# A change to a kernel

A Trainium2 kernel in raw Bass. Each change is traced through the code before it is run; then its result is given, and at the end why.

## The inputs

From the reference program:

~~~python
D_MODEL = 1024
BATCH = 1
SEQ = 1024
DEPTH = 1
DEC_BATCH = 1
DEC_SEQ = 32
PAST_LEN = 128
CHUNK = 64
Q_BLOCK = 128
T_BLOCK = 256
N_MEM = 256
EPS = 1e-6
NEG_INF = -1e30
MLA_HEADS = 8
MLA_Q_LORA = 384
MLA_KV_LORA = 256
MLA_NOPE = 64
MLA_ROPE = 32
MLA_V = 64
ROPE_THETA = 10000.0
MLA_SCALE = (MLA_NOPE + MLA_ROPE) ** -0.5
DIFF_HEADS = 8
DIFF_DH = 32
DIFF_V = 2 * DIFF_DH
DIFF_SCALE = DIFF_DH ** -0.5
MEM_HEADS = 4
MEM_DH = 128
MEM_SCALE = MEM_DH ** -0.5
PEER_HEADS = 8
PEER_NKEYS = 128
PEER_EXPERTS = PEER_NKEYS * PEER_NKEYS
PEER_DKEY = 256
PEER_HALF = PEER_DKEY // 2
PEER_TOPK = 16
BR_A = MLA_HEADS * MLA_V
BR_B = DIFF_HEADS * DIFF_V
BR_M = MEM_HEADS * MEM_DH
IN_SIZES = (MLA_Q_LORA, MLA_KV_LORA, MLA_ROPE, DIFF_HEADS * 2 * DIFF_DH, DIFF_HEADS * 2 * DIFF_DH, BR_B, BR_M)
IN_WIDTH = MLA_Q_LORA + MLA_KV_LORA + MLA_ROPE + 3 * DIFF_HEADS * 2 * DIFF_DH + BR_M
kernel_name = "streaming_hybrid_mla_diffattn_peer_step"
~~~

The reference program's inputs, by name, type and shape:

~~~text
x_prompt: float32 [1, 1024, 1024]
x_sample: float32 [1, 32, 1024]
cache_mla_ckv: float32 [1, 1, 128, 256]
cache_mla_krope: float32 [1, 1, 128, 32]
cache_diff_k: float32 [1, 1, 128, 8, 64]
cache_diff_v: float32 [1, 1, 128, 8, 64]
cache_mem_k: float32 [1, 1, 256, 4, 128]
cache_mem_v: float32 [1, 1, 256, 4, 128]
mem_prompt: float32 [1, 256, 1024]
norm_mix: float32 [1, 1024]
w_in: float32 [1, 1024, 2720]
mla_q_norm: float32 [1, 384]
w_uq: float32 [1, 384, 768]
mla_kv_norm: float32 [1, 256]
w_uk: float32 [1, 256, 512]
w_uv: float32 [1, 256, 512]
diff_lq1: float32 [1, 32]
diff_lk1: float32 [1, 32]
diff_lq2: float32 [1, 32]
diff_lk2: float32 [1, 32]
diff_subln: float32 [1, 64]
norm_mem: float32 [1, 1024]
w_mem_kv: float32 [1, 1024, 1024]
w_br_a: float32 [1, 512, 1024]
w_br_b: float32 [1, 512, 1024]
w_br_m: float32 [1, 512, 1024]
w_gate: float32 [1, 1024, 3072]
b_gate: float32 [1, 3072]
w_o: float32 [1, 1024, 1024]
norm_ffn: float32 [1, 1024]
peer_wq: float32 [1, 1024, 2048]
peer_subkeys: float32 [1, 8, 2, 128, 128]
peer_u: float32 [1, 16384, 1024]
peer_v: float32 [1, 16384, 1024]
norm_final: float32 [1024]
~~~

## The kernel

This version passes the check below. Parts that the changes do not touch are left out, as marked.

~~~python
from contextlib import ExitStack
import numpy as np
import concourse.bass as bass
from concourse import mybir
F32 = mybir.dt.float32
I32 = mybir.dt.int32
U32 = mybir.dt.uint32
ALU = mybir.AluOpType
ACT = mybir.ActivationFunctionType
AX = mybir.AxisListType.X
P = 128
D = 1024
DC = D // P
SEQ, DEC, PAST = 1024, 32, 128
TOK = SEQ + DEC
TILES = -(-TOK // P)
# ... lines 17 to 22 left out
HEADS = 8
NOPE, ROPE, VD = 64, 32, 64
QK = NOPE + ROPE
Q_LORA, KV_LORA = 384, 256
BR = 512
DDH = 32
MEM_HEADS, MDH = 4, 128
MLA_SCALE = QK ** -0.5
DIFF_SCALE = DDH ** -0.5
# ... lines 32 to 38 stand in the diff
IN_W = Z_CUTS[-1]
def until(eng, sem, value, passed):
    eng.wait_ge(sem, value)
    if not isinstance(value, int):
        eng.sem_inc(passed, 1)
# ... lines 44 to 48 left out
def tools(nc, ctx, tag):
    sems = []
    ctx.callback(clear, nc, sems)
    def sb(name, shape, dt=F32):
        return ctx.enter_context(nc.sbuf_tensor(f"{tag}_{name}", shape, dt))
    def psum(name, shape):
        return ctx.enter_context(nc.psum_tensor(f"{tag}_{name}", shape, F32))
    def sem(name):
# ... lines 57 to 72 stand in the diff
    pool.affine_select(out=ident[:, :], in_=ident[:, :], compare_op=ALU.not_equal, fill=1.0, base=0,
                       pattern=[[-1, P]], channel_multiplier=1).then_inc(made, 1)
def project_inputs(nc, a, s):
    MMS, TURNS = 10, 11
    with ExitStack() as ctx:
        sb, psum, sem = tools(nc, ctx, "A")
# ... lines 79 to 133 left out
        def _(sp):
            for w, name in ((g_mix, "norm_mix"), (g_q, "mla_q_norm"), (g_kv, "mla_kv_norm")):
                sp.dma_start(w[:, :], a[name].to_broadcast(list(w.shape))).then_inc(gains, 16)
            w_view = a["w_in"].rearrange("(c p) n -> p c n", p=P)
            for i, (lo, hi) in enumerate(Z_COLS):
                sp.dma_start(w_in[:, :, lo:hi], w_view[:, :, lo:hi]).then_inc(w_z[i], 16)
# ... lines 140 to 169 left out
            sp.wait_ge(v_out, 16 * TILES)
            sp.wait_ge(kv_out, 32 * TILES)
            for i in range(2):
                sp.wait_ge(h_out[i], 16 * ((TILES + 1 - i) // 2))
                sp.wait_ge(d_out[i], 32 * ((TILES + 1 - i) // 2))
            for q in t_out.values():
                sp.wait_ge(q, 16 * TILES)
        @block.tensor
        def _(pe):
            def turn(n, bank, blocks, top):
# ... lines 180 to 183 left out
                last.then_inc(turned, 1)
            def product(n, bank, lhs, w, lo, hi):
# ... lines 186 to 190 left out
                last.then_inc(mm_done, 1)
# ... lines 192 to 371 left out
def cached_and_memory_keys(nc, a, s):
    with ExitStack() as ctx:
# ... lines 374 to 429 left out
        def _(pe):
            count = {"turn": 0, "mm": 0}
            def turn(blocks, top=P):
# ... lines 433 to 437 left out
                last.then_inc(turned, 1)
                count["turn"] += 1
            def product(lhs, w, lo):
# ... lines 441 to 446 left out
                last.then_inc(mm_done, 1)
# ... lines 448 to 522 left out
KEY_TILES = SEQ // P
SAMPLE_KEYS = PAST + DEC
LAM_INIT = 0.8 - 0.6
PAIRS = HEADS // 2
ALIBI_STEP = 2.0 ** (-8.0 * 2 / HEADS)
class Span:
    def __init__(self, tiles, groups):
        self.tiles = tiles
        self.lo = tiles[0] * P
        self.hi = min(TOK, (tiles[-1] + 1) * P)
        self.n = self.hi - self.lo
        self.groups = groups
        self.width = self.n // groups
# ... lines 536 to 543 stand in the diff
        for u in range(heads):
            for t in span.tiles:
                keys = MEM if kind == "mem" else (t + 1) * P if t < KEY_TILES else SAMPLE_KEYS
                jobs.append((kind, u, t, keys, slot, group))
# ... lines 548 to 554 stand in the diff
    JOBS = len(jobs)
    NT = len(span.tiles)
# ... lines 557 to 559 left out
    LAST = {k: max(i for i, j in enumerate(jobs) if j[0] == k) for k in ("mla", "diff", "mem")}
    WIDTH = {"mla": VD, "diff": VD, "mem": MDH}
    def done(g, per, n):
        return g * per + (per + n + 1)
    with ExitStack() as ctx:
        sb, psum, sem = tools(nc, ctx, tag)
# ... lines 566 to 594 left out
        steps, dist = shifted_s[0][:, :].bitcast(I32), probs[0]
        K_IN = 48 if span.sample else 16
# ... lines 597 to 602 left out
        mixed, turned, t_copied = sem("mixed"), sem("turned"), sem("t_copied")
# ... lines 604 to 619 stand in the diff
            for i, name in enumerate(("diff_lq1", "diff_lk1", "diff_lq2", "diff_lk2")):
                sp.dma_start(lam_in[:, i, :], a[name].to_broadcast([P, DDH])).then_inc(small_in, 16)
            sp.dma_start(subln[:, :], a["diff_subln"].to_broadcast([P, VD])).then_inc(small_in, 16)
            def tiles(src):
                return src.rearrange("(t p) n -> p t n", p=P)
            def load_keys(buf, top_row, src, c, signal):
                view = src.rearrange("c p n -> p c n")[:, bass.ds(c, 1), :]
                parts = [(0, 0, span.keys)] + [(SEQ, CACHE, PAST), (SEQ + PAST, SEQ, DEC)] * span.sample
                for lo, src_lo, n in parts:
                    sp.dma_start(buf[0:top_row, lo:lo + n].unsqueeze(1), view[:, :, src_lo:src_lo + n]).then_inc(signal, 16)
            def load_values(buf, rows, cache, g, signal):
                cols = bass.ds(g * P, P)
                sp.dma_start(buf[:, 0:span.keys // P, :], tiles(rows[0:span.keys, :])[:, :, cols]).then_inc(signal, 16)
                if span.sample:
# ... lines 634 to 640 stand in the diff
                    view = s["qT"].rearrange("c p n -> p c n")[:, bass.ds(g * 2 + u, 1), q_cols]
                    sp.dma_start(q_mla[u][0:QK, :].unsqueeze(1), view).then_inc(in_mla[u], 16)
                    load_keys(k_mla[u], QK, s["kT"], g * 2 + u, in_mla[u])
                until(sp, pv_done, done(g, JOBS, LAST["mla"] - JOBS), passed)
                load_values(v_mla, s["vm"], s["vm"][CACHE:CACHE + PAST, :], g, in_vmla)
                until(sp, pv_done, done(g, JOBS, LAST["diff"] - JOBS), passed)
                sp.dma_start(q_diff[:, :].unsqueeze(1), s["dqT"].rearrange("c p n -> p c n")[:, bass.ds(g, 1), q_cols]).then_inc(in_diff, 16)
                load_keys(k_diff, P, s["dkT"], g, in_diff)
                load_values(v_diff, s["dv"], a["cache_diff_v"], g, in_diff)
                until(sp, pv_done, done(g, JOBS, LAST["mem"] - JOBS), passed)
                sp.dma_start(q_mem[:, :].unsqueeze(1), s["mqT"].rearrange("c p n -> p c n")[:, bass.ds(g, 1), q_cols]).then_inc(in_mem, 16)
                for m, v in enumerate((s["mv"], a["cache_mem_v"])[0:MEMS]):
                    sp.dma_start(k_mem[:, m, :].unsqueeze(1), s["mkT"][m].rearrange("h p n -> p h n")[:, bass.ds(g, 1), :]).then_inc(in_mem, 16)
                    sp.dma_start(v_mem[:, m, :, :], tiles(v)[:, :, bass.ds(g * P, P)]).then_inc(in_mem, 16)
            loop(sp, loads)
        @block.gpsimd
        def _(pool):
# ... lines 658 to 666 stand in the diff
                if k < 2:
                    until(pe, exped, done(g, SLOTS, -1), passed)
                elif 2 * NT <= k - 2 < 6 * NT:
# ... lines 670 to 672 left out
            def scores(g, i):
                kind, u, t, keys, slot, _ = jobs[i]
                if t == span.tiles[0]:
                    per, signal = {"mla": (16 + K_IN, in_mla[u]), "diff": (16 + K_IN + K_IN, in_diff),
# ... lines 677 to 679 left out
                lo = 0 if t < KEY_TILES else SEQ
                for m in range(2 if kind == "diff" else 1):
                    free_slot(g, slot + m)
                    out = ps_s[(slot + m) % 2]
                    for c in range(0, keys, 512):
# ... lines 685 to 687 left out
                        elif kind == "diff":
                            part = slice(DDH * (2 * u + m), DDH * (2 * u + m + 1))
# ... lines 690 to 692 left out
                        last = pe.matmul(out[:, c:c + n], lhs, rhs, start=True, stop=True)
                    last.then_inc(scored, 1)
            def bank_free(g, n):
                until(pe, t_copied, done(g, TURNS, n - BANKS if n >= BANKS else -1), passed)
            def turn(g, i):
# ... lines 698 to 702 left out
                for n, c in enumerate(range(0, keys, BLOCKS * P)):
# ... lines 704 to 707 left out
                    last.then_inc(turned, 1)
            def weigh(g, i):
# ... lines 710 to 715 left out
                for b in range(blocks):
# ... lines 717 to 722 left out
                    last = pe.matmul(ps_o[i % BANKS][:, 0:WIDTH[kind]], pT[i % 2][0:w, b * P:(b + 1) * P], v,
                                     start=(b == 0), stop=(b == blocks - 1))
                last.then_inc(pv_done, 1)
            def turn_o(g):
                for n, kind in enumerate(("mla", "diff", "mem")):
# ... lines 728 to 731 left out
                    for c in range(O_GROUPS):
                        group = GROUPS + O_GROUPS * n + c
                        bank_free(g, group)
                        for b in range(BLOCKS * c, min(BLOCKS * c + BLOCKS, NT)):
                            last = pe.transpose(ps_t[group % BANKS][:, (b - BLOCKS * c) * P:(b - BLOCKS * c + 1) * P], o[kind][:, b, :], ident[:, :])
                        last.then_inc(turned, 1)
            pe.wait_ge(made, 2)
            pe.sem_inc(scored, SLOTS)
# ... lines 740 to 754 stand in the diff
                turn_o(g)
            loop(pe, pair)
        @block.scalar
        def _(act):
# ... lines 759 to 766 left out
            def copy(g, i):
                _, _, _, keys, _, group = jobs[i]
                until(act, pv_done, done(g, JOBS, i - 2 if i >= 2 else -1), passed)
                for n, c in enumerate(range(0, keys, BLOCKS * P)):
# ... lines 771 to 773 left out
                    if full:
                        last = act.activation(pT[i % 2][:, c:c + full], bank[:, 0:full], ACT.Copy)
                    if (keys - c) % P and keys - c < BLOCKS * P:
                        w = (keys - c) % P
                        last = act.activation(pT[i % 2][0:w, c + full:c + full + P], bank[0:w, full:full + P], ACT.Copy)
                    last.then_inc(t_copied, 1)
            act.wait_ge(iota_done, 1)
            act.activation(dist[:, :], steps, ACT.Abs).then_inc(dist_done, 1)
            act.wait_ge(lam_summed, 1)
            act.activation(lam_exp[:, :], lam_sum[:, :], ACT.Exp).then_inc(lam_exped, 1)
            act.sem_inc(exped, SLOTS)
            act.sem_inc(t_copied, TURNS)
# ... lines 786 to 803 stand in the diff
                        group = GROUPS + O_GROUPS * n + c
                        until(act, turned, done(g, TURNS, group), passed)
                        k = min(BLOCKS, NT - BLOCKS * c)
                        act.activation(oT[kind][:, BLOCKS * c:BLOCKS * c + k, :].rearrange("p t n -> p (t n)"),
                                       ps_t[group % BANKS][:, 0:k * P], ACT.Copy).then_inc(t_copied, 1)
                    until(act, t_copied, done(g, TURNS, group), passed)
                    view = s["oT"].rearrange("c p n -> p c n")[:, bass.ds(g + PAIRS * n, 1), span.lo:span.lo + NT * P]
                    act.dma_start(view, oT[kind][:, :, :].rearrange("p t n -> p (t n)").unsqueeze(1)).then_inc(oT_out, 16)
            loop(act, pair)
            act.wait_ge(oT_out, 48 * (PAIRS + 1))
        @block.vector
        def _(dve):
            def maximum(g, i):
# ... lines 817 to 819 left out
                if kind == "diff":
                    for m in range(2):
                        if m:
                            until(dve, scored, done(g, SLOTS, slot + 1), passed)
                        lo = D - P - t * P if t < KEY_TILES else D - P - PAST
# ... lines 825 to 862 left out
            def norm_o(g):
                until(dve, o_roots, g + 2, passed)
                dve.reciprocal(o_rs[:, :], o_root[:, :])
                dve.drain()
                n = 2 * NT
                dve.tensor_tensor(o_sq[:, :, :], heads_view, o_rs[:, :].unsqueeze(2).to_broadcast([P, n, VD]), ALU.mult)
                dve.drain()
                dve.tensor_tensor(heads_view, o_sq[:, :, :], g_o[:, :].unsqueeze(1).to_broadcast([P, n, VD]), ALU.mult).then_inc(o_normed, 1)
# ... lines 871 to 884 left out
            dve.sem_inc(shifted, 2 * MIXES)
            dve.sem_inc(maxed, JOBS)
            dve.sem_inc(mixed, MIXES)
            dve.sem_inc(o_taken, JOBS)
# ... lines 889 to 903 stand in the diff
                        square_o()
                        for u in range(2):
# ... lines 906 to 918 stand in the diff
    n_iter = DC // 2
    def done(g, n):
        return g * UNITS + (UNITS + n + 1)
    with ExitStack() as ctx:
        sb, psum, sem = tools(nc, ctx, tag)
        hT, oT = sb("hT", [P, DC, span.n]), sb("oT", [P, BRANCHES * 4, span.n])
# ... lines 925 to 928 left out
        part, acc = sb("part", [P, GROUP]), sb("acc", [P, GROUP])
# ... lines 930 to 935 left out
        block = ctx.enter_context(nc.Block())
        def loop(eng, body):
            if ex:
                for g in range(n_iter):
                    body(g)
            else:
# ... lines 942 to 949 stand in the diff
                e = bass.ds(g * (2 * P) + par * P, P)
                for b in range(BRANCHES):
                    w = a["w_gate"][:, b * D:(b + 1) * D].rearrange("(c p) n -> p c n", p=P)
                    sp.dma_start(w_gate[par][:, b, :, :], w[:, :, e]).then_inc(w_ready[par], 16)
                for b, name in enumerate(("w_br_a", "w_br_b", "w_br_m")):
                    w = a[name].rearrange("(c p) n -> p c n", p=P)
                    sp.dma_start(w_br[par][:, b, :, :], w[:, :, e]).then_inc(w_ready[par], 16)
            def loads(g):
                for par in range(2):
                    until(sp, projected, done(g, (par + 1) * HALF - 1 - UNITS), passed)
                    load_weights(g, par)
            loop(sp, loads)
        @block.gpsimd
# ... lines 963 to 969 stand in the diff
            pe.wait_ge(h_in, 16)
            pe.wait_ge(o_in, 16)
            def blocks(g):
                for n in range(UNITS):
# ... lines 974 to 981 left out
                    for c in range(4):
                        last = pe.matmul(ps_b[n % 2][:, 0:GROUP], w_br[par][:, b, c, :], oT[:, 4 * b + c, tok], start=(c == 0), stop=(c == 3))
                    last.then_inc(projected, 1)
# ... lines 985 to 987 left out
        def _(act):
            act.dma_start(hT[:, :, :], s["hT"].rearrange("c p n -> p c n")[:, :, span.lo:span.hi]).then_inc(h_in, 16)
            act.dma_start(oT[:, :, :], s["oT"].rearrange("c p n -> p c n")[:, :, span.lo:span.hi]).then_inc(o_in, 16)
            act.wait_ge(b_in, 16)
            act.sem_inc(opened, UNITS)
# ... lines 993 to 1003 left out
        def _(dve):
            dve.sem_inc(gated, UNITS)
# ... lines 1006 to 1018 left out
def project_out(nc, a, s, mergedT, h2T, span, tag, ex=None, tile=None, heads=None):
    rows, NT = span.rows, len(span.tiles)
    with ExitStack() as ctx:
        sb, psum, sem = tools(nc, ctx, tag)
# ... lines 1023 to 1027 left out
        h2 = [sb(f"h2{i}", [P, D]) for i in range(2)]
        ms, root, rs = sb("ms", [P, 2]), sb("root", [P, 2]), sb("rs", [P, 2])
        ps_o = [psum(f"out{i}", [P, D]) for i in range(2)]
        ps_t = [psum(f"turn{i}", [P, 512]) for i in range(2)]
        made, w_in, g_in = sem("identity"), sem("w_in"), sem("g_in")
        x_in = [sem(f"x_in{i}") for i in range(2)]
# ... lines 1034 to 1040 stand in the diff
            make_identity(pool, ident, made)
            if ex:
                ex.pool_tile(pool, tile, heads)
        @block.sync
        def _(sp):
# ... lines 1046 to 1048 left out
            sp.dma_start(g_ffn[:, :], a["norm_ffn"].to_broadcast([P, D])).then_inc(g_in, 16)
# ... lines 1050 to 1054 left out
            for t in range(NT):
                if t >= 2:
                    sp.wait_ge(added, t - 1)
                sp.dma_start(xt[t % 2][0:rows[t], :], a["x_all"][span.lo + t * P:span.lo + t * P + rows[t], :]).then_inc(x_in[t % 2], 16)
# ... lines 1059 to 1064 left out
        def _(pe):
            def project(t):
# ... lines 1067 to 1069 left out
                for i in range(2):
                    for c in range(DC):
                        last = pe.matmul(ps_o[t % 2][0:r, 512 * i:512 * i + 512], mergedT[:, c, t * P:t * P + r],
                                         w_o[:, c, 512 * i:512 * i + 512], start=(c == 0), stop=(c == DC - 1))
                last.then_inc(projected, 1)
# ... lines 1075 to 1077 left out
            for t in range(NT):
# ... lines 1079 to 1082 left out
                for i in range(2):
                    if t or i >= 2:
                        pe.wait_ge(t_copied, 2 * t + i - 1)
                    for b in range(4):
# ... lines 1087 to 1093 stand in the diff
                act.wait_ge(squares, t + 1)
                act.activation(root[0:rows[t], t % 2:t % 2 + 1], ms[0:rows[t], t % 2:t % 2 + 1], ACT.Sqrt).then_inc(roots, 1)
            for t in range(NT):
                take_root(t)
                r = rows[t]
                for i in range(2):
# ... lines 1100 to 1106 stand in the diff
            for t in range(NT):
                r, p = rows[t], t % 2
# ... lines 1109 to 1115 left out
                dve.tensor_tensor_reduce(out=h2[p][0:r, :], in0=x1[p][0:r, :], in1=x1[p][0:r, :], scale=1.0 / D, scalar=EPS,
                                         op0=ALU.mult, op1=ALU.add, accum_out=ms[0:r, p:p + 1]).then_inc(squares, 1)
                dve.drain()
                dve.wait_ge(roots, t + 1)
                dve.reciprocal(rs[0:r, p:p + 1], root[0:r, p:p + 1])
# ... lines 1121 to 1127 stand in the diff
    SETS = 2 * HALF
    SCORES = 2 * NT
    n_iter = HEADS // 2
    def done(g, per, n):
        return g * per + (per + n + 1)
    with ExitStack() as ctx:
        sb, psum, sem = tools(nc, ctx, tag)
# ... lines 1135 to 1149 left out
        def loop(eng, body):
            if ex:
                for g in range(n_iter):
                    body(g)
            else:
# ... lines 1155 to 1162 stand in the diff
                w = a["peer_wq"].rearrange("(c p) n -> p c n", p=P)
# ... lines 1164 to 1175 left out
        def _(pe):
            pe.sem_inc(scored, SCORES)
            def head_pair(g):
                for par in range(2):
                    until(pe, w_ready[par], g * 32 + 32, passed)
                    for i in range(HALF):
                        n, j, t = par * HALF + i, i // span.groups, i % span.groups
                        until(pe, q_copied, done(g, SETS, n - 2), passed)
                        for c in range(DC):
                            last = pe.matmul(ps_q[n % 2][:, 0:GROUP], w_q[par][:, c, j * P:(j + 1) * P],
                                             h2T[:, c, t * GROUP:(t + 1) * GROUP], start=(c == 0), stop=(c == DC - 1))
                        last.then_inc(queried, 1)
                        experts_beside("pe", pe, g, n)
                    until(pe, q_copied, done(g, SETS, par * HALF + HALF - 1), passed)
                    for t in range(NT):
                        n = par * NT + t
                        until(pe, s_copied, done(g, SCORES, n - 2), passed)
                        for j in range(2):
                            last = pe.matmul(ps_s[n % 2][0:rows[t], j * P:(j + 1) * P], qT[par][:, j, t * P:t * P + rows[t]],
                                             skT[par][:, j, :], start=True, stop=True)
                        last.then_inc(scored, 1)
            loop(pe, head_pair)
        @block.scalar
        def _(act):
            act.sem_inc(q_copied, SETS)
            for i in range(2):
                act.sem_inc(sc_out[i], 16 * (1 + span.sample))
# ... lines 1203 to 1218 left out
            for i in range(2):
                act.wait_ge(sc_out[i], 16 * (1 + span.sample) * (n_iter + 1))
        @block.vector
        def _(dve):
            dve.sem_inc(s_copied, SCORES)
            def head_pair(g):
                for par in range(2):
                    for i in range(HALF):
                        experts_beside("dve", dve, g, par * HALF + i)
                    per = 16 * (1 + span.sample)
# ... lines 1229 to 1235 left out
PACK = P // DEC
PROMPT_GROUPS = KEY_TILES * HEADS
# ... lines 1238 to 1246 stand in the diff
class Experts:
    def __init__(self, nc, ctx, a, s):
        self.nc, self.a, self.s = nc, a, s
        sb, psum, sem = tools(nc, ctx, "G")
# ... lines 1251 to 1262 left out
        self.part, self.partf = sb("part", [P, 2, TOPK], U32), sb("partf", [P, 2, TOPK])
# ... lines 1264 to 1286 left out
        self.diag_made, self.weighed, self.added = sem("diag_made"), sem("weighed"), sem("added")
        self.y_taken, self.squares, self.roots = sem("y_taken"), sem("squares"), sem("roots")
# ... lines 1289 to 1302 stand in the diff
        return n * len(ON_PE) + (len(ON_PE) + ON_PE.index(c) + 1)
# ... lines 1304 to 1310 stand in the diff
        pool.dma_start(self.g_fin[:, :], self.a["norm_final"].to_broadcast([P, D])).then_inc(self.g_in, 16)
        self.pool_run(pool, 0)
# ... lines 1313 to 1328 left out
    def pool_run(self, pool, t):
        n = t * HEADS
        for i in range(2):
            self.load_scores(pool, n + i, i % 2)
        if t:
            pool.wait_ge(self.h2_copied, t)
        self.load_h2(pool, t)
        pool.wait_ge(self.ranked, n + 1)
        for c in range(TOPK):
            if n or c >= SLOTS_G:
                pool.wait_ge(self.dotted, n * TOPK + c - SLOTS_G + 1)
            self.gather(pool, self.u_rows[c % SLOTS_G], self.a["peer_u"], 0, c, self.u_in[c % SLOTS_G])
        self.load_scores(pool, n + 2, 0)
    def pool_tile(self, pool, t, heads):
        sample = isinstance(t, int) and t == SAMPLE
        for h in heads:
            n = t * HEADS + h
            follow = self.follows(t, h)
            if self.ranks_group(t, h):
                self.load_scores(pool, n + RANK_AHEAD, (h + 1) % 2)
            if follow:
                until(pool, self.ranked, n + 2, self.passed)
            for c in range(TOPK):
                k = c % SLOTS_G
                count, signal = (self.added_at, self.added) if c in ON_DVE else (self.weighed_at, self.weighed)
                last_use = count(n, c - SLOTS_G) if c >= SLOTS_G else count(n - 1, c + SLOTS_G)
                until(pool, signal, last_use, self.passed)
                self.gather(pool, self.v_rows[k], self.a["peer_v"], h % HEADS, c, self.v_in[k])
                if follow:
                    until(pool, self.dotted, n * TOPK + (TOPK + c - SLOTS_G + 1), self.passed)
                    self.gather(pool, self.u_rows[k], self.a["peer_u"], (h + 1) % HEADS, c, self.u_in[k])
                if c == SLOTS_G and h == (0 if sample else 2):
                    until(pool, self.y_ready, t + 1, self.passed)
                    r = DEC if sample else P
                    before = slice(t * P, (t + 1) * P) if isinstance(t, int) else bass.ds(t * P, P)
                    own = slice(t * P, t * P + r) if isinstance(t, int) else bass.ds(t * P, P)
                    pool.dma_start(self.s["y"][before, :], self.y[:, :]).then_inc(self.y_out, 16)
                    pool.dma_start(self.x1[0:r, :], self.s["x1"][own, :]).then_inc(self.x1_in, 16)
                if c == SLOTS_G and h == 3 and not self.last_of_run(t):
                    until(pool, self.h2_copied, t + 1, self.passed)
                    self.load_h2(pool, t + 1)
    def rank(self, dve, m, par, slot, piece):
# ... lines 1371 to 1401 left out
        else:
# ... lines 1403 to 1412 left out
            for j in range(2):
                half = hot[:, j * TOPK:(j + 1) * TOPK, :]
# ... lines 1415 to 1432 left out
    def copy_h2(self, dve, t):
        until(dve, self.h2_in, 16 * (t + 1) if not (isinstance(t, int) and t == SAMPLE) else 16 * (SAMPLE + PACK), self.passed)
# ... lines 1435 to 1441 stand in the diff
        dve.tensor_copy(fold[:, :], ident[:, 0:DEC])
        for q in range(1, PACK):
            dve.drain()
            dve.tensor_tensor(fold[:, :], fold[:, :], ident[:, DEC * q:DEC * (q + 1)], ALU.add)
        dve.memset(self.y[:, :], 0.0)
        dve.drain()
        dve.sem_inc(self.fold_made, 1)
        dve.sem_inc(self.y_ready, 1)
        dve.sem_inc(self.added, len(ON_DVE))
        dve.sem_inc(self.y_taken, 1)
        dve.wait_ge(self.g_in, 16)
        self.dve_run(dve, 0)
    def dve_run(self, dve, t):
        n = t * HEADS
        for m in range(2):
            for piece in range(4):
                self.rank(dve, n + m, m, m, piece)
            self.gate(dve, n + m, m)
        self.copy_h2(dve, t)
        for c in range(TOPK):
            self.dot(dve, n, 0, c)
        self.weigh(dve, n, 0, 0)
        for piece in range(4):
            self.rank(dve, n + 2, 0, 2, piece)
        self.gate(dve, n + 2, 2)
# ... lines 1467 to 1495 left out
    def dve_finish(self, dve, t):
# ... lines 1497 to 1499 left out
        if sample:
            dve.wait_ge(self.weighed, (GROUPS_ALL + 1) * len(ON_PE) + 1)
# ... lines 1502 to 1520 left out
        act.activation(self.egate[:, :], self.best[:, :], ACT.Exp, bias=self.nbest[:, 0:1], accum_out=self.esum[:, 0:1]).then_inc(self.gate_exped, 1)
# ... lines 1522 to 1528 stand in the diff
    def act_run(self, act, t):
        n = t * HEADS
        self.gate_exp(act, n)
        self.gate_exp(act, n + 1)
        self.gelu(act, n, 0)
        self.gate_exp(act, n + 2)
    def act_diag(self, act, t, h, c):
# ... lines 1536 to 1547 left out
    def act_rest(self, act, t, h, c):
# ... lines 1549 to 1553 left out
    def act_finish(self, act, t):
# ... lines 1555 to 1562 stand in the diff
        n, k, i = t * HEADS + h, c % SLOTS_G, ON_PE.index(c)
        sample = isinstance(t, int) and t == SAMPLE
# ... lines 1565 to 1569 left out
        for half in range(2):
            cols = slice(512 * half, 512 * (half + 1))
            last = pe.matmul(self.ps_y[0:r, cols], self.diag[i % DIAGS][:, 0:r], self.v_rows[k][:, cols],
                             start=(h == 0 and i == 0), stop=(not sample and h == HEADS - 1 and c == ON_PE[-1]))
        last.then_inc(self.weighed, 1)
    def pe_finish(self, pe, t):
        if isinstance(t, int) and t == SAMPLE:
            pe.wait_ge(self.added, self.added_at(GROUPS_ALL - 1, ON_DVE[-1]))
            for half in range(2):
# ... lines 1579 to 1605 stand in the diff
                with pool.Fori(0, loops) as i:
                    self.pool_tile(pool, i + first, range(HEADS))
                self.pool_tile(pool, KEY_TILES - 1, range(HEADS))
                self.pool_tile(pool, SAMPLE, range(HEADS // PACK))
                pool.wait_ge(self.y_ready, SAMPLE + 2)
                pool.dma_start(self.s["y"][P + SEQ:P + TOK, :], self.y[0:DEC, :]).then_inc(self.y_out, 16)
                pool.wait_ge(self.y_out, 16 * (SAMPLE + 2))
            @block.vector
            def _(dve):
                self.dve_run(dve, first)
                tiles("dve", dve)
            @block.scalar
            def _(act):
                self.act_run(act, first)
                tiles("act", act)
            @block.tensor
            def _(pe):
                tiles("pe", pe)
def build(nc, a, outs):
    s = dict(outs)
    for name, shape in (("hT", (DC, P, ROWS)), ("vm", (KEYS, BR)), ("kT", (HEADS, QK, KEYS)), ("qT", (HEADS, QK, ROWS)),
                        ("dkT", (4, P, KEYS)), ("dqT", (4, P, ROWS)), ("mqT", (MEM_HEADS, P, ROWS)),
                        ("mkT", (2, MEM_HEADS, P, MEM)), ("oT", (3 * BR // P, P, ROWS)), ("skT", (2 * HEADS, P, P)),
                        ("x1", (ROWS, D)), ("h2", (ROWS, D)), ("h2T", (DC, P, ROWS)), ("sc", (66, P, 2 * P))):
# ... lines 1630 to 1652 stand in the diff
            "cache_mla_ckv", "cache_mla_krope", "cache_diff_k", "cache_diff_v", "cache_mem_k", "cache_mem_v",
            "mem_prompt"]
def rotary_table():
    half = ROPE // 2
# ... lines 1657 to 1700 left out
~~~

## The check

Each version is built for the chip and then run in the instruction-level simulator with its race detector on. The run must end, and the outputs must be finite and agree with the reference within bounds. A version can fail by a data race, a semaphore race, a deadlock, NaN or inf, wrong values, a read of memory that it has not written, or a refusal by the build. The simulator fills memory that was never written with NaN and refuses most reads of bytes that still belong to an earlier tile.

## Change 1, to the kernel above

~~~diff
--- before.py
+++ after.py
@@ -32,7 +32,6 @@
 MEM_SCALE = MDH ** -0.5
 CHUNK = 64
 TOPK = 16
-ATOMS = HEADS * TOPK
 Z_CUTS = [0, Q_LORA, Q_LORA + KV_LORA + ROPE]
 Z_CUTS += [Z_CUTS[-1] + BR * (i + 1) for i in range(4)]
 Z_COLS = list(zip(Z_CUTS[:-1], Z_CUTS[1:]))
@@ -57,16 +56,16 @@
         sems.append(nc.alloc_semaphore(name=f"{tag}_{name}"))
         return sems[-1]
     return sb, psum, sem
-def beside(ex, kind, eng, tile, steps, i, of, half=None):
+def beside(ex, kind, eng, tile, heads, i, of, half=None):
     if ex:
-        groups = len(steps) // TOPK
+        groups = len(heads)
         q = next(q for q in range(groups) if i < of * (q + 1) // groups)
         first, last = of * q // groups, of * (q + 1) // groups
         share = range(TOPK * (i - first) // (last - first), TOPK * (i - first + 1) // (last - first))
         if half is not None:
             share = (share[:len(share) // 2], share[len(share) // 2:])[half]
         for c in share:
-            ex.atom(kind, eng, tile, steps.start + q * TOPK + c)
+            ex.atom(kind, eng, tile, heads[q], c)
 def make_identity(pool, ident, made):
     pool.memset(ident[:, :], 0.0).then_inc(made, 1)
     pool.wait_ge(made, 1)
@@ -536,8 +535,7 @@
         self.sample = self.hi == TOK
         self.keys = SEQ if self.sample else self.hi
         self.rows = [min(P, TOK - t * P) for t in tiles]
-FIRST = Span(list(range(KEY_TILES // 2)), 1)
-SECOND = Span(list(range(KEY_TILES // 2, TILES)), 2)
+SPANS = [Span(list(range(lo, hi)), 1) for lo, hi in ((0, 2), (2, 5), (5, TILES))]
 def attention_jobs(span, blocks):
     jobs, slot, group = [], 0, 0
     for kind, heads in (("mla", 2), ("diff", 2), ("mem", 1)):
@@ -548,7 +546,7 @@
                 slot += 2 if kind == "diff" else 1
                 group += -(-keys // (blocks * P))
     return jobs, slot, group
-def attention(nc, a, s, span, tag, ex=None):
+def attention(nc, a, s, span, tag, ex=None, tiles=None):
     BLOCKS = 4
     BANKS = 1 if ex else 2
     jobs, SLOTS, GROUPS = attention_jobs(span, BLOCKS)
@@ -604,16 +602,20 @@
         pv_done, o_taken = sem("pv_done"), sem("o_taken")
         o_squares, o_roots, o_normed, oT_out = sem("o_squares"), sem("o_roots"), sem("o_normed"), sem("oT_out")
         def loop(eng, body):
-            if ex:
+            if not ex:
+                with eng.Fori(0, PAIRS) as g:
+                    body(g, None, None)
+            elif len(tiles) == 1:
+                per = HEADS // PAIRS
+                for g in range(PAIRS):
+                    body(g, tiles[0], range(g * per, (g + 1) * per))
+            else:
+                per = HEADS // 2
                 with eng.Fori(0, PAIRS // 2) as t:
                     for half in range(2):
-                        body(t * 2 + half, t, half)
-            else:
-                with eng.Fori(0, PAIRS) as g:
-                    body(g, None, None)
-        def experts_beside(kind, eng, t, half, i, share=None):
-            if ex:
-                beside(ex, kind, eng, t, range(half * (ATOMS // 2), (half + 1) * (ATOMS // 2)), i, JOBS, share)
+                        body(t * 2 + half, t + tiles[0], range(half * per, (half + 1) * per))
+        def experts_beside(kind, eng, tile, heads, i, share=None):
+            beside(ex, kind, eng, tile, heads, i, JOBS, share)
         block = ctx.enter_context(nc.Block())
         @block.sync
         def _(sp):
@@ -634,7 +636,7 @@
                     sp.dma_start(buf[:, KEY_TILES, :], cache[:, cols]).then_inc(signal, 16)
                     sp.dma_start(buf[0:DEC, KEY_TILES + 1, :], rows[SEQ:TOK, cols]).then_inc(signal, 16)
             q_cols = slice(span.lo, span.lo + NT * P)
-            def loads(g, t, half):
+            def loads(g, tile, heads):
                 for u in range(2):
                     last = max(j[4] for j in jobs if j[0] == "mla" and j[1] == u)
                     until(sp, scored, done(g, SLOTS, last - SLOTS), passed)
@@ -658,9 +660,12 @@
             make_identity(pool, ident, made)
             pool.iota(steps, pattern=[[1, D]], base=P - D, channel_multiplier=-1).then_inc(iota_done, 1)
             if ex:
-                ex.pool_start(pool)
-                with pool.Fori(0, PAIRS // 2) as t:
-                    ex.pool_tile(pool, t, range(HEADS))
+                ex.pool_start(pool, tiles[0])
+                if len(tiles) == 1:
+                    ex.pool_tile(pool, tiles[0], range(HEADS))
+                else:
+                    with pool.Fori(0, len(tiles)) as t:
+                        ex.pool_tile(pool, t + tiles[0], range(HEADS))
         @block.tensor
         def _(pe):
             def free_slot(g, k):
@@ -740,15 +745,15 @@
             pe.sem_inc(turned, TURNS)
             pe.sem_inc(pv_done, JOBS)
             if ex:
-                ex.pe_start(pe)
-            def pair(g, tile, half):
+                ex.pe_start(pe, tiles[0])
+            def pair(g, tile, heads):
                 scores(g, 0)
                 for i in range(JOBS):
                     if i + 1 < JOBS:
                         scores(g, i + 1)
-                    experts_beside("pe", pe, tile, half, i, 0)
+                    experts_beside("pe", pe, tile, heads, i, 0)
                     turn(g, i)
-                    experts_beside("pe", pe, tile, half, i, 1)
+                    experts_beside("pe", pe, tile, heads, i, 1)
                     if i >= 1:
                         weigh(g, i - 1)
                 weigh(g, JOBS - 1)
@@ -786,18 +791,18 @@
             act.sem_inc(o_roots, 1)
             act.sem_inc(oT_out, 48)
             if ex:
-                ex.act_start(act)
-            def pair(g, tile, half):
+                ex.act_start(act, tiles[0])
+            def pair(g, tile, heads):
                 exp(g, 0)
                 for i in range(JOBS):
-                    experts_beside("act_diag", act, tile, half, i)
+                    experts_beside("act_diag", act, tile, heads, i)
                     copy(g, i)
                     if i + 1 < JOBS:
                         exp(g, i + 1)
                     if i == LAST["diff"] + 2:
                         until(act, o_squares, g + 2, passed)
                         act.activation(o_root[:, :], o_ms[:, :], ACT.Sqrt).then_inc(o_roots, 1)
-                    experts_beside("act_rest", act, tile, half, i)
+                    experts_beside("act_rest", act, tile, heads, i)
                 until(act, oT_out, g * 48 + 48, passed)
                 for n, kind in enumerate(("mla", "diff", "mem")):
                     for c in range(O_GROUPS):
@@ -889,15 +894,15 @@
             dve.sem_inc(o_squares, 1)
             dve.sem_inc(o_normed, 1)
             if ex:
-                ex.dve_start(dve)
-            def pair(g, tile, half):
+                ex.dve_start(dve, tiles[0])
+            def pair(g, tile, heads):
                 maximum(g, 0)
                 for i in range(JOBS):
                     if jobs[i][0] == "diff":
                         mix(g, i)
                     if i >= 2:
                         take_o(g, i - 2)
-                    experts_beside("dve", dve, tile, half, i, 0)
+                    experts_beside("dve", dve, tile, heads, i, 0)
                     if i + 1 < JOBS:
                         maximum(g, i + 1)
                     if i == LAST["diff"] + 2:
@@ -906,13 +911,13 @@
                             dve.tensor_scalar(bias[u][:, :], bias[u][:, :], ALIBI_STEP, None, ALU.mult)
                     if i == LAST["diff"] + 3:
                         norm_o(g)
-                    experts_beside("dve", dve, tile, half, i, 1)
+                    experts_beside("dve", dve, tile, heads, i, 1)
                 take_o(g, JOBS - 2)
                 take_o(g, JOBS - 1)
             loop(dve, pair)
 BRANCHES = 3
 QUERY = 2 * P
-def merge_branches(nc, a, s, mergedT, span, tag, ex=None, tile=None):
+def merge_branches(nc, a, s, mergedT, span, tag, ex=None, tile=None, heads=None):
     GROUP = span.width
     HALF = BRANCHES * span.groups
     UNITS = 2 * HALF
@@ -942,8 +947,7 @@
                 with eng.Fori(0, n_iter) as g:
                     body(g)
         def experts_beside(kind, eng, g, n):
-            if ex:
-                beside(ex, kind, eng, tile, range(ATOMS), g * UNITS + n, n_iter * UNITS)
+            beside(ex, kind, eng, tile, heads, g * UNITS + n, n_iter * UNITS)
         @block.sync
         def _(sp):
             def load_weights(g, par):
@@ -963,7 +967,7 @@
         def _(pool):
             pool.dma_start(b_gate[:, :, :], a["b_gate"].rearrange("p (b e) -> p b e", e=DC)).then_inc(b_in, 16)
             if ex:
-                ex.pool_tile(pool, tile, range(HEADS))
+                ex.pool_tile(pool, tile, heads)
         @block.tensor
         def _(pe):
             pe.sem_inc(projected, UNITS)
@@ -1034,7 +1038,6 @@
         projected, added, squares, roots, normed = (sem(n) for n in ("projected", "added", "squares", "roots", "normed"))
         turned, t_copied = sem("turned"), sem("t_copied")
         rows_out = [sem(f"rows_out{i}") for i in range(2)]
-        steps = range(heads.start * TOPK, heads.stop * TOPK) if ex else None
         block = ctx.enter_context(nc.Block())
         @block.gpsimd
         def _(pool):
@@ -1087,7 +1090,7 @@
                         c = 4 * i + b
                         last = pe.transpose(ps_t[i][:, b * P:b * P + r], h2[t % 2][0:r, c * P:(c + 1) * P], ident[0:r, 0:r])
                     last.then_inc(turned, 1)
-                beside(ex, "pe", pe, tile, steps, t, NT)
+                beside(ex, "pe", pe, tile, heads, t, NT)
         @block.scalar
         def _(act):
             def take_root(t):
@@ -1100,7 +1103,7 @@
                     act.wait_ge(turned, 2 * t + i + 1)
                     act.activation(h2T[:, 4 * i:4 * i + 4, t * P:t * P + r],
                                    ps_t[i][:, :].rearrange("p (c n) -> p c n", n=P)[:, :, 0:r], ACT.Copy).then_inc(t_copied, 1)
-                beside(ex, "act", act, tile, steps, t, NT)
+                beside(ex, "act", act, tile, heads, t, NT)
         @block.vector
         def _(dve):
             dve.wait_ge(g_in, 16)
@@ -1121,7 +1124,7 @@
                 dve.drain()
                 dve.scalar_tensor_tensor(out=h2[p][0:r, :], in0=x1[p][0:r, :], scalar=rs[0:r, p:p + 1], in1=g_ffn[0:r, :],
                                          op0=ALU.mult, op1=ALU.mult).then_inc(normed, 1)
-                beside(ex, "dve", dve, tile, steps, t, NT)
+                beside(ex, "dve", dve, tile, heads, t, NT)
 def score_experts(nc, a, s, h2T, span, tag, ex=None, tile=None, heads=None):
     rows, NT, GROUP = span.rows, len(span.tiles), span.width
     HALF = 2 * span.groups
@@ -1155,8 +1158,7 @@
                 with eng.Fori(0, n_iter) as g:
                     body(g)
         def experts_beside(kind, eng, g, n):
-            if ex:
-                beside(ex, kind, eng, tile, range(heads.start * TOPK, heads.stop * TOPK), g * SETS + n, n_iter * SETS)
+            beside(ex, kind, eng, tile, heads, g * SETS + n, n_iter * SETS)
         @block.sync
         def _(sp):
             def load_weights(g, par):
@@ -1238,9 +1240,9 @@
 GROUPS_ALL = PROMPT_GROUPS + HEADS // PACK
 RANK_AHEAD = 3
 SAMPLE = KEY_TILES
-RUNS = {0: len(FIRST.tiles), len(FIRST.tiles): TILES}
+RUN_ENDS = [span.tiles[-1] + 1 for span in SPANS]
 LOWEST = -3.0e38
-DVE_SLOTS = (1, 4, 6)
+DVE_SLOTS = (3, 7)
 ON_DVE = [c for c in range(TOPK) if c % SLOTS_G in DVE_SLOTS]
 ON_PE = [c for c in range(TOPK) if c % SLOTS_G not in DVE_SLOTS]
 DIAGS = next(n for n in (4, 5, 6) if len(ON_PE) % n == 0)
@@ -1289,14 +1291,14 @@
         self.y_ready, self.y_out = sem("y_ready"), sem("y_out")
     @staticmethod
     def last_of_run(t):
-        return isinstance(t, int) and t + 1 in RUNS.values()
+        return isinstance(t, int) and t + 1 in RUN_ENDS
     def follows(self, t, h):
         heads = HEADS // PACK if isinstance(t, int) and t == SAMPLE else HEADS
         return not (self.last_of_run(t) and h == heads - 1)
     def ranks_group(self, t, h):
         if not isinstance(t, int) or t == SAMPLE:
             return not isinstance(t, int)
-        end = GROUPS_ALL if t >= len(FIRST.tiles) else len(FIRST.tiles) * HEADS
+        end = min(next(end for end in RUN_ENDS if t < end) * HEADS, GROUPS_ALL)
         return t * HEADS + h + RANK_AHEAD < end
     @staticmethod
     def weighed_at(n, c):
@@ -1304,7 +1306,9 @@
     @staticmethod
     def added_at(n, c):
         return n * len(ON_DVE) + (len(ON_DVE) + ON_DVE.index(c) + 1)
-    def pool_start(self, pool):
+    def pool_start(self, pool, t):
+        if t:
+            return self.pool_run(pool, t)
         make_identity(pool, self.ident, self.made)
         pool.iota(self.ranks[:, :], pattern=[[1, TOPK]], base=0, channel_multiplier=0,
                   allow_small_or_imprecise_dtypes=True).then_inc(self.ranks_made, 1)
@@ -1435,7 +1439,9 @@
         dve.drain()
         dve.tensor_copy(self.h2[:, :], self.h2_next[:, :]).then_inc(self.h2_copied, 1)
         dve.drain()
-    def dve_start(self, dve):
+    def dve_start(self, dve, t):
+        if t:
+            return self.dve_run(dve, t)
         dve.wait_ge(self.made, 2)
         dve.wait_ge(self.ranks_made, 1)
         fold, ident = self.fold, self.ident
@@ -1522,7 +1528,9 @@
     def gelu(self, act, m, par):
         until(act, self.group_dotted, m + 1, self.passed)
         act.activation(self.gelus[par][:, :], self.dots[par][:, :], ACT.Gelu).then_inc(self.gelu_done, 1)
-    def act_start(self, act):
+    def act_start(self, act, t):
+        if t:
+            return self.act_run(act, t)
         act.wait_ge(self.made, 2)
         act.sem_inc(self.diag_made, 2 * len(ON_PE))
         self.act_run(act, 0)
@@ -1555,8 +1563,9 @@
         r = DEC if isinstance(t, int) and t == SAMPLE else P
         until(act, self.squares, t + 1, self.passed)
         act.activation(self.root[0:r, :], self.ms[0:r, :], ACT.Sqrt).then_inc(self.roots, 1)
-    def pe_start(self, pe):
-        pe.sem_inc(self.weighed, len(ON_PE))
+    def pe_start(self, pe, t):
+        if t == 0:
+            pe.sem_inc(self.weighed, len(ON_PE))
     def pe_step(self, pe, t, h, c):
         if c not in ON_PE:
             return
@@ -1579,27 +1588,29 @@
                 cols = slice(512 * half, 512 * (half + 1))
                 last = pe.matmul(self.ps_y[0:DEC, cols], self.fold[:, :], self.acc[:, cols], start=False, stop=True)
             last.then_inc(self.weighed, 1)
-    def atom(self, kind, eng, t, k):
+    def atom(self, kind, eng, t, h, c):
         parts = {"pe": (self.pe_step, self.pe_finish), "dve": (self.dve_step, self.dve_finish),
                  "act": (self.act_diag, self.act_rest, self.act_finish),
                  "act_diag": (self.act_diag,), "act_rest": (self.act_rest, self.act_finish)}[kind]
-        last = k == (TOPK * HEADS // PACK if isinstance(t, int) and t == SAMPLE else ATOMS) - 1
+        groups = HEADS // PACK if isinstance(t, int) and t == SAMPLE else HEADS
+        last = h == groups - 1 and c == TOPK - 1
         for part in parts:
             if part not in (self.pe_finish, self.dve_finish, self.act_finish):
-                part(eng, t, k // TOPK, k % TOPK)
+                part(eng, t, h, c)
             elif last:
                 part(eng, t)
-    def second_run(self):
-        first, loops = len(FIRST.tiles), KEY_TILES - 1 - len(FIRST.tiles)
+    def last_run(self):
+        first, loops = SPANS[-1].tiles[0], KEY_TILES - 1 - SPANS[-1].tiles[0]
         with self.nc.Block() as block:
+            def steps(kind, eng, t, heads):
+                for h in range(heads):
+                    for c in range(TOPK):
+                        self.atom(kind, eng, t, h, c)
             def tiles(kind, eng):
                 with eng.Fori(0, loops) as i:
-                    for k in range(ATOMS):
-                        self.atom(kind, eng, i + first, k)
-                for k in range(ATOMS):
-                    self.atom(kind, eng, KEY_TILES - 1, k)
-                for k in range(TOPK * HEADS // PACK):
-                    self.atom(kind, eng, SAMPLE, k)
+                    steps(kind, eng, i + first, HEADS)
+                steps(kind, eng, KEY_TILES - 1, HEADS)
+                steps(kind, eng, SAMPLE, HEADS // PACK)
             @block.gpsimd
             def _(pool):
                 self.pool_run(pool, first)
@@ -1630,23 +1641,25 @@
         s[name] = nc.dram_tensor(f"scratch_{name}", shape, F32, kind="Internal").ap()
     project_inputs(nc, a, s)
     cached_and_memory_keys(nc, a, s)
-    attention(nc, a, s, FIRST, "C1")
+    attention(nc, a, s, SPANS[0], "C0")
     with ExitStack() as ctx:
-        mergedT = ctx.enter_context(nc.sbuf_tensor("mergedT1", [P, DC, FIRST.n], F32))
-        merge_branches(nc, a, s, mergedT, FIRST, "D1")
-        h2T = ctx.enter_context(nc.sbuf_tensor("h2T1", [P, DC, FIRST.n], F32))
-        project_out(nc, a, s, mergedT, h2T, FIRST, "E1")
-        score_experts(nc, a, s, h2T, FIRST, "F1")
+        mergedT = ctx.enter_context(nc.sbuf_tensor("mergedT0", [P, DC, SPANS[0].n], F32))
+        merge_branches(nc, a, s, mergedT, SPANS[0], "D0")
+        h2T = ctx.enter_context(nc.sbuf_tensor("h2T0", [P, DC, SPANS[0].n], F32))
+        project_out(nc, a, s, mergedT, h2T, SPANS[0], "E0")
+        score_experts(nc, a, s, h2T, SPANS[0], "F0")
     with ExitStack() as experts_ctx:
         ex = Experts(nc, experts_ctx, a, s)
-        attention(nc, a, s, SECOND, "C2", ex)
-        with ExitStack() as ctx:
-            mergedT = ctx.enter_context(nc.sbuf_tensor("mergedT2", [P, DC, SECOND.n], F32))
-            merge_branches(nc, a, s, mergedT, SECOND, "D2", ex, 2)
-            h2T = ctx.enter_context(nc.sbuf_tensor("h2T2", [P, DC, SECOND.n], F32))
-            project_out(nc, a, s, mergedT, h2T, SECOND, "E2", ex, 3, range(0, 3))
-            score_experts(nc, a, s, h2T, SECOND, "F2", ex, 3, range(3, HEADS))
-        ex.second_run()
+        for i, span in enumerate(SPANS[1:], 1):
+            *first, last = SPANS[i - 1].tiles
+            attention(nc, a, s, span, f"C{i}", ex, first)
+            with ExitStack() as ctx:
+                mergedT = ctx.enter_context(nc.sbuf_tensor(f"mergedT{i}", [P, DC, span.n], F32))
+                merge_branches(nc, a, s, mergedT, span, f"D{i}", ex, last, range(0, 5))
+                h2T = ctx.enter_context(nc.sbuf_tensor(f"h2T{i}", [P, DC, span.n], F32))
+                project_out(nc, a, s, mergedT, h2T, span, f"E{i}", ex, last, range(5, 6))
+                score_experts(nc, a, s, h2T, span, f"F{i}", ex, last, range(6, HEADS))
+        ex.last_run()
 _WEIGHTS = ["norm_mix", "w_in", "mla_q_norm", "w_uq", "mla_kv_norm", "w_uk", "w_uv", "diff_lq1", "diff_lk1",
             "diff_lq2", "diff_lk2", "diff_subln", "norm_mem", "w_mem_kv", "w_br_a", "w_br_b", "w_br_m", "w_gate",
             "b_gate", "w_o", "norm_ffn", "peer_wq", "peer_subkeys", "peer_u", "peer_v", "norm_final",
~~~

### Trace

1. The diff in order.
 - `ATOMS` is removed. `beside` now takes `heads` and calls `ex.atom(kind, eng, tile, h, c)`.
 - FIRST/SECOND become three spans, tiles 0-1, 2-4 and 5-8, all with `groups` 1.
 - `attention` gets `tiles`. `loop` has three forms: no experts, one tile unrolled, or a loop over tiles. `loads`, `pair` and pool pass `heads`.
 - `merge_branches` gets `heads`. `project_out` and `score_experts` drop `steps`.
 - `RUNS` becomes `RUN_ENDS`. `DVE_SLOTS` becomes (3, 7).
 - `last_of_run` and `ranks_group` use `RUN_ENDS`. The four `*_start` methods get `t`.
 - `atom` takes (h, c). `second_run` becomes `last_run`.
 - `build` runs C0..F0 alone, then C1..F1 and C2..F2 beside expert runs.

2. Span numbers. TOK = 1056 and TILES = 9. Span 0 is lo 0, hi 256, n 256. Span 1 is 256..640, n 384. Span 2 is 640..1056, n 416, with `sample` true. Widths of 256, 384 and 416 fp32 stay below 512, so each matmul output `ps_b[n % 2][:, 0:GROUP]` fits one bank of 2 KiB. Allocation shapes of `ps_b` and `ps_q` are left out.

3. Does SBUF grow? In D2, n falls from 544 to 416. `hT` shrinks by 8*128*4 = 4096 bytes per partition and `oT` by 12*128*4 = 6144. `part` and `acc` grow by 144*4 = 576 each. The balance is a reduction among the printed buffers.

4. Attention job counts depend on NT. `attention_jobs` appends one job per (kind, u, tile), with 2, 2 and 1 heads, so JOBS = 5*NT. Passing code had NT 4 (JOBS 20) and NT 5 (JOBS 25). The new spans have NT 2, 3 and 4, so JOBS is 10, 15 and 20. LAST for NT = 2: mla jobs are 0..3, diff 4..7, mem 8..9, so `LAST["mla"]` = 3, `LAST["diff"]` = 7 and `LAST["mem"]` = 9.

5. Do the steps pinned to `LAST["diff"]` still fall inside `range(JOBS)`? On ACT, `if i == LAST["diff"] + 2:` gives i = 9, which is the last trip of `range(10)`, so the Sqrt is issued. On DVE the same test gives i = 9, after `take_o(g, 7)` on that trip, so `square_o()` runs. Then `if i == LAST["diff"] + 3:` gives 10. `for i in range(JOBS)` ends at 9, so `norm_o(g)` is never emitted for span 0.

6. The general condition: 4*NT - 1 + 3 <= 5*NT - 1, thus NT >= 3. NT 4 gave 18 <= 19. New span 1 gives 14 <= 14, just inside. Span 0 gives 10 against 9, outside. The code after the loop is only `take_o(g, JOBS - 2)` and `take_o(g, JOBS - 1)`, so nothing printed calls `norm_o` in its place.

7. What does the missing call take away? `norm_o` holds `until(dve, o_roots, g + 2, passed)`, the reciprocal, the two multiplies, of which the second writes `heads_view`, and the only printed `.then_inc(o_normed, 1)`. The seed `dve.sem_inc(o_normed, 1)` leaves the semaphore at 1. A consumer in pair g that follows the g + 2 pattern of `o_roots` and `o_squares` needs 2 in pair 0. The natural consumer is `turn_o` on PE, which transposes `o["diff"]`. Its lines 728 to 731, where the wait on each kind would stand, are left out. The seed only makes sense for a wait counted one pair ahead.

8. Follow pair 0 of C0. PE finishes `weigh(g, 9)`, enters `turn_o(0)`, transposes mla and reaches diff needing `o_normed` at 2. DVE has issued `square_o()`, `take_o(0, 8)` and `take_o(0, 9)`, and goes on to pair 1. There `maximum(1, 0)` needs scores that PE has not issued. ACT goes into the oT copies and stops at `until(act, turned, done(g, TURNS, group), passed)` for the diff group. SP waits on `scored` and `pv_done` for later pairs. All four stand still.

9. Were the wait absent, the diff output would lack the root-mean-square factor and `diff_subln`, giving finite wrong values. That is the weaker alternative, as the seeded semaphore exists for a consumer.

10. Expert indexing. `first, last` are [0] and 1 for C1/D1, then [2, 3] and 4 for C2/D2. For one tile, g = 0..3 takes heads 0-1, 2-3, 4-5, 6-7. For two tiles, t*2 + half covers g 0..3 with heads 0-3 and 4-7. D, E and F cover heads 0-4, 5 and 6-7, which is all eight. `last_run` takes tiles 5 and 6 in the loop, then 7 and SAMPLE 8. Coverage is complete.

11. `beside` with no experts: `if ex:` encloses `len(heads)`, so `heads=None` in span 0 is never used. In E1, of = 3 with one group gives shares 0:5, 5:10, 10:16, sixteen in all.

12. Slot split. The use of `c - SLOTS_G` and `c + SLOTS_G` within 16 fits SLOTS_G = 8. ON_DVE is then 3, 7, 11, 15, ON_PE has 12 entries and DIAGS is 4, dividing 12. Position c and c + 8 share one class, so `added_at` and `weighed_at` index valid members. `stop` uses `ON_PE[-1]` = 14, and `pe_finish` is still called on c = 15, because `atom` tests `last` outside `pe_step`.

13. Rank-ahead: in run 1 the `end` is 16. In run 2, dynamic t reaches 3, and 3*8 + 7 + 3 = 34 lies below 40. In the last run 6*8 + 10 = 58 lies below 66. `*_start(t)` for t = 2 reaches only the run prologue, and one-time seeds stay in the t = 0 path. No fault appears there.

14. Weighing: the dropped `norm_o` in span 0 is certain on every schedule and sits in the first attention block, ahead of all expert code. The forecast is a hang in C0, pair 0, on `o_normed`; wrong values are what remains if the unseen PE wait were missing.

Verdict before the run: it deadlocks (chance of passing: 3 in 100).

### Result

The version deadlocked.

~~~text
DeadlockException: Deadlock detected!
simulate(): machine quiescent with 5 timeline(s) still parked — deadlock:
  The program has branches, so an instruction said to be still to come may never run.
  Core 0: PE is stuck at I-2223 (EventSemaphore, just before kernel.py:741): C0_o_normed (Sem123) is 1 and must be >= 2. Everything found on this core that adds to it has run; DVE I-2458 (EventSemaphore) is the last in program order.
  Core 0: PL is stuck at I-2669 (EventSemaphore, just after kernel.py:661): barrier_Pool_Activation_PE_DVE_SP_gather (Sem96) is 0 and must be >= 4. ACT I-2660 (Drain) would add 1, but comes 14 instructions after I-2411, where ACT is stuck; 103 more instructions would add to it.
  Core 0: DVE is stuck at I-2470 (EventSemaphore, just before kernel.py:837): C0_scored (Sem112) is 28 and must be >= 29. PE I-1960 (Matmult, kernel.py:698) adds 1 on each pass of its loop, and PE is stuck in that loop at I-2223; 13 more instructions would add to it.
  Core 0: ACT is stuck at I-2411 (EventSemaphore, just before kernel.py:812): C0_turned (Sem117) is 24 and must be >= 25. PE I-1974 (Matmult, kernel.py:712) adds 1 on each pass of its loop, and PE is stuck in that loop at I-2223; 12 more instructions would add to it.
  Core 0: SP is stuck at I-1861 (EventSemaphore, just before kernel.py:644): C0_scored (Sem112) is 28 and must be >= 30. PE I-1960 (Matmult, kernel.py:698) adds 1 on each pass of its loop, and PE is stuck in that loop at I-2223; 13 more instructions would add to it.
~~~

## Trying a fix

Steps 5 to 8 found this: PE waits for `C0_o_normed` at 2 and it stays at 1, because `norm_o(g)` needs i = 10 while JOBS = 10. The repair must emit it once per pair, after `square_o()`, also for NT = 2; trip 9 allows that.

~~~diff
--- before.py
+++ after.py
@@ -910,5 +910,5 @@
                         for u in range(2):
                             dve.tensor_scalar(bias[u][:, :], bias[u][:, :], ALIBI_STEP, None, ALU.mult)
-                    if i == LAST["diff"] + 3:
+                    if i == min(LAST["diff"] + 3, JOBS - 1):
                         norm_o(g)
                     experts_beside("dve", dve, tile, heads, i, 1)
~~~

In C0, trip 9 now issues `square_o()` and then `norm_o(g)`, whose wait on `o_roots` is met by the Sqrt that ACT issues on its own trip 9; that needs no later DVE work. Spans with NT 3 and 4 keep i = 14 and 18. The pair order of all counts stays. The remaining risk is a second fault in C1 to the last run, where spans, slot split and partly left-out expert code had not been reached. Chance of passing: 77 in 100.

The patched version passed the check.

The run confirms the patch: it cures the fault, since `norm_o(g)` is now emitted once per pair in every span. The passed check also covers the later expert spans that the forecast left open; the patched version was not run on a chip. In span 0 DVE now waits for the Sqrt before `take_o(g, 8)` and `take_o(g, 9)`; spans of 3 and 4 tiles keep their trips. That the Sqrt needs no later DVE work rested partly on left-out lines.

## Why change 1 failed

By the code, an action pinned to `LAST["diff"] + 3` is emitted only if that index is below JOBS, which takes NT >= 3. The passing kernel had NT 4 and 5, where the step fell at 18 of 0..19 and 22 of 0..24.

A chip would hang too (not run): the Trainium skill's "Debugging Trainium Hangs" names unsatisfiable semaphore waits as a cause of hangs.

The trace in hindsight. The forecast was right, by the real cause. Steps 5 and 6 decided it, and both hold. Step 7 placed PE's wait in left-out lines of `turn_o` by inference; the message confirms that the wait exists, which also settles the doubt of step 9. Step 8's stops for DVE, ACT and SP match the message. Step 12 inferred SLOTS_G = 8 from its printed uses, as its definition is left out; the patched version passed with the slot split as the change left it.

To carry over. When a change shrinks a trip count, check each action pinned to one index (`i == LAST[...] + k`) against the new last trip, for every span, and find what else signals if that action is never emitted.
